# A change to a kernel

A Trainium2 kernel in Tile. Each change is traced through the code before it is run; then its result is given, and at the end why.

## The inputs

From the reference program:

~~~python
D_MODEL = 1024
BATCH = 1
SEQ = 1024
DEPTH = 2
GRID_W = 64
CTX_LEN = 256
W_A = 256
H_A = 4
DH_A = 64
HGRN_CHUNK = 16
W_B = 384
H_B = 4
DH_B = 96
MLSTM_CHUNK = 64
W_C = 384
H_C = 6
DH_C = 64
WIN_ROWS = 8
WIN_COLS = 16
W_MIX = W_A + W_B + W_C
ROPE_BASE = 10000.0
EPS = 1e-6
SPLITS = (('a_q', W_A), ('a_ff', W_A), ('a_fb', W_A), ('a_i', W_A), ('a_z', W_A),
          ('b_q', W_B), ('b_k', W_B), ('b_v', W_B), ('b_o', W_B), ('b_z', W_B), ('b_g', 4 * H_B),
          ('c_q', W_C), ('c_k', W_C), ('c_v', W_C), ('c_z', W_C))
P_IN = 5 * W_A + 5 * W_B + 4 * H_B + 4 * W_C
kernel_name = 'hybrid_hgrn2_mlstm_natten_block'
_drawn_inputs = setup_inputs
def setup_inputs(seed: int = 0) -> dict:
    key = jax.random.key(seed)
    ks = jax.random.split(key, 16)
    nrm = jax.random.normal
    f32 = jnp.float32
    gate_b = jnp.concatenate([0.1 * nrm(ks[12], (DEPTH, 2, H_B), f32),
                              3.0 + 0.5 * nrm(ks[13], (DEPTH, 2, H_B), f32)], axis=1)
    return {
        'x': nrm(ks[0], (BATCH, SEQ, D_MODEL), f32),
        'c': nrm(ks[1], (BATCH, D_MODEL), f32),
        'ctx': nrm(ks[2], (BATCH, CTX_LEN, D_MODEL), f32),
        'c_ctx': nrm(ks[3], (D_MODEL,), f32),
        'w_mod': 0.5 * D_MODEL ** -0.5 * nrm(ks[4], (DEPTH, D_MODEL, 3 * D_MODEL), f32),
        'b_mod': 0.02 * nrm(ks[5], (DEPTH, 3 * D_MODEL), f32),
        'g_pre': 1.0 + 0.02 * nrm(ks[6], (DEPTH, D_MODEL), f32),
        'g_post': 1.0 + 0.02 * nrm(ks[7], (DEPTH, D_MODEL), f32),
        'w_in': D_MODEL ** -0.5 * nrm(ks[8], (DEPTH, D_MODEL, P_IN), f32),
        'w_out': W_MIX ** -0.5 * nrm(ks[9], (DEPTH, W_MIX, D_MODEL), f32),
        'hgrn_lb': 0.5 * nrm(ks[10], (DEPTH, 2, W_A), f32),
        'hgrn_gn': 1.0 + 0.02 * nrm(ks[11], (DEPTH, W_A), f32),
        'mlstm_gate_b': gate_b,
        'mlstm_gn': 1.0 + 0.02 * nrm(ks[14], (DEPTH, W_B), f32),
        'na_rpb': 0.02 * nrm(ks[15], (DEPTH, H_C, 2 * WIN_ROWS - 1, 2 * WIN_COLS - 1), f32),
    }
def setup_inputs(seed=0):
    import zlib
    import numpy as np
    out = dict(_drawn_inputs(seed))
    spreads = {}
    factors = {'g_pre': 3.484,
     'g_post': 6.747,
     'hgrn_lb': 4.275,
     'hgrn_gn': 8.0,
     'mlstm_gn': 8.0,
     'na_rpb': 8.0}
    for name, (base, spread) in spreads.items():
        noise = np.random.default_rng([zlib.crc32(name.encode()), seed]).standard_normal(out[name].shape)
        drawn = base * np.exp(spread * noise) if base else spread * noise
        out[name] = __import__('jax').numpy.asarray(drawn.astype(out[name].dtype))
    for name, factor in factors.items():
        out[name] = (out[name] * factor).astype(out[name].dtype)
    return out
~~~

## The kernel

This version passes the check below. Parts that the changes do not touch are left out, as marked.

~~~python
import math
from itertools import zip_longest
from contextlib import ExitStack, nullcontext
import numpy as np
import concourse.bass as bass
import concourse.tile as tile
from concourse import mybir
F32 = mybir.dt.float32
F32R = mybir.dt.float32r
U8 = mybir.dt.uint8
BF16 = mybir.dt.bfloat16
AF = mybir.ActivationFunctionType
ALU = mybir.AluOpType
PSUM = bass.MemoryType.PSUM
DRAM = bass.MemoryType.DRAM
P = 128
D = 1024
KD = 8
T = 1024
TC = 256
TA = T + TC
PR = 4000
NT = TA // P
NCX = TC // P
LA = 64
NCH = TA // LA
# ... lines 27 to 30 left out
HB, DB = 4, 96
HA, DA = 4, 64
HC, DC = 6, 64
LEVELS = (1, 2, 4, 8, 16, 32)
KC0 = (0, 8, 24, 40)
KCW = (24, 32, 32, 24)
NWIN = 12 * 32
WW = 608
MT = 36
ORDER = ("p0 p1 v q0 p2 f0 f1 p3 q1 f2 f3 G0 G1 e0 G2 c0 d0 G3 e1 G4 c1 d1 e2 G5 c2 d2 G6 G7 W",) * 2
ORDER = ORDER[0] + "".join(f" o{t}" for t in range(10)), ORDER[1] + "".join(f" o{t}" for t in range(2, 10))
PC0 = 50
HG = [sum(1 << 3 * k + g for g in range(3) for k in range(8) if c[g] >> k & 1) for c in ((0, 127, 85), (0, 255, 85))]
PB = 2
S0 = 3
# ... lines 46 to 52 stand in the diff
    with ctx:
        _build(ctx, tc, nc, I, out, dbg, upto)
def _build(ctx, tc, nc, I, out, dbg, upto):
    pool = lambda name, bufs, **k: ctx.enter_context(tc.tile_pool(name=name, bufs=bufs, **k))
    cst = pool("cst", 1)
    sm = pool("sm", 2)
    wp = pool("wp", 7)
    hxp = pool("hxp", 1)
    wk = pool("wk", 1)
    pp = pool("pp", 2, space=PSUM)
    pb = pool("pb", 2, space=PSUM)
    pm = pool("pm", 2, space=PSUM)
    dr = pool("dr", 1, space=DRAM)
    V, A, G, PE = nc.vector, nc.scalar, nc.gpsimd, nc.tensor
    def wt(i, shape, name, dtype=F32):
        return wk.tile(shape, dtype, tag=f"s{i}", name=name)
    def wpt(tag, name, dtype=F32):
        return wp.tile([P, WW], dtype, tag=tag, name=name, bufs={"wh": 7, "wl": 6, "wr": 2}[tag])
    def tqt(name, n=512):
        return sm.tile([P, n], F32, tag="tq", name=name, bufs=3)
    def ahead(n):
        return tc.high_priority(offset=n) if n else nullcontext()
    x1d = dr.tile([TA, D], F32, name="x1d")
    yTd = [dr.tile([D, TA], F32, name=f"yTd{l}") for l in range(2)]
    gTd = [dr.tile([D, TA], F32, name=f"gTd{l}") for l in range(2)]
    ggd = [dr.tile([KD, 2, P], F32, name=f"ggd{l}") for l in range(2)]
    qsd = [dr.tile([2 * P, TA], F32, name=f"qsd{l}") for l in range(2)]
    fsd = [dr.tile([2, HA, P, TA], F32, name=f"fsd{l}") for l in range(2)]
    vsd = [dr.tile([2, P, NT, P], F32, name=f"vsd{l}") for l in range(2)]
    rwd = [dr.tile([8, TA], F32, name=f"rwd{l}") for l in range(2)]
    acd = [dr.tile([8, NT], F32, name=f"acd{l}") for l in range(2)]
    def x_src(l, t):
        if l == 0:
            return I["ctx"][t * P:(t + 1) * P] if t < NCX else I["x"][(t - NCX) * P:(t - NCX + 1) * P]
# ... lines 87 to 89 left out
    def load_x(l, t):
        x = wt(XS[l][t], [P, D], f"xi{l}_{t}")
# ... lines 92 to 94 left out
    nc.sync.dma_start(ident, I["ident"])
    mhalf = cst.tile([P, 32], F32, name="mhalf")
    V.memset(mhalf, -0.5)
    ones = cst.tile([P, LA], F32, name="ones")
# ... lines 99 to 102 left out
    nc.sync.dma_start(cc, I["cc"])
    cth = sm.tile([P, KD, 2], F32, name="cth", bufs=1)
    A.activation(cth, cc, AF.Tanh, scale=0.5)
    V.scalar_tensor_tensor(cc, cth, 1.0, cc, op0=ALU.add, op1=ALU.mult)
    V.tensor_scalar(cc, cc, 0.5, None, op0=ALU.mult)
# ... lines 108 to 115 left out
    lmask = cst.tile([P, len(LEVELS), LA], U8, name="lmask")
    gbr = cst.tile([MT, 2, 2], F32, name="gbr")
    gnc = cst.tile([P, 2, KD], F32, name="gnc")
    nc.sync.dma_start(lbt, I["lb"])
# ... lines 120 to 123 left out
    V.memset(lk[:, 0], -math.log(2.0))
# ... lines 125 to 127 left out
    A.activation(sp, sp, AF.Ln, bias=1.0)
    V.scalar_tensor_tensor(sp, dd, 0.0, sp, op0=ALU.min, op1=ALU.subtract)
    V.tensor_tensor(dd, sp, dd, op=ALU.subtract)
    V.tensor_scalar(lk[:, 1], dd, -math.log(2.0), None, op0=ALU.add)
# ... lines 132 to 134 left out
    def constants():
        nc.sync.dma_start(rot0, I["rot0"])
        nc.sync.dma_start(rot1, I["rot1"])
        t = tqt("lmaskf")[:, 0:len(LEVELS) * LA].rearrange("p (l t) -> p l t", t=LA)
        nc.sync.dma_start(t, I["lmask"])
        V.tensor_copy(lmask, t)
        nc.sync.dma_start(gbr, I["gate_b"])
        V.memset(gnc[:, :, 5:KD], 0.5)
        nc.sync.dma_start(gnc[:, :, 0:5], I["gn"])
# ... lines 144 to 146 left out
    for l in range(2):
        mv.append(cst.tile([P, 2, KD, 2], F32, name=f"mv{l}"))
        gm.append(cst.tile([P, KD, 2], F32, name=f"gm{l}"))
# ... lines 150 to 152 left out
        A.activation(dst, src, AF.Identity, bias=bmod[:, l, j:j + 1], scale=gpp[:, l, s - 1, k:k + 1] if s else 1.0)
    def gate_row(l):
        ps = pm.tile([P, 512], F32, tag="pm", name=f"gmps{l}")
        PE.transpose(ps[0:2 * KD, 0:P], gm[l].rearrange("p k w -> p (k w)"), ident)
        gr = sm.tile([2 * KD, P], F32, tag="On", name=f"gr{l}", bufs=1)
        V.tensor_copy(gr, ps[0:2 * KD, 0:P])
        nc.sync.dma_start(ggd[l].rearrange("k w c -> (k w) c"), gr)
    def silu_row(dst, th):
        A.activation(th, dst, AF.Tanh, scale=0.5)
        V.scalar_tensor_tensor(dst, th, 1.0, dst, op0=ALU.add, op1=ALU.mult)
        V.tensor_scalar(dst, dst, 0.5, None, op0=ALU.mult)
    def dots(dst, w, rows, junk):
        for i, r in enumerate(rows):
            V.tensor_tensor_reduce(out=junk, in0=w, in1=r, scale=1.0, scalar=0.0, op0=ALU.mult, op1=ALU.add, accum_out=dst[:, i:i + 1])
    rest = [(0, 16 + k) for k in range(KD)] + [(1, j) for j in range(3 * KD)]
    part = cst.tile([P, 2, len(rest), 2], F32, name="part")
    RQ = 256
    def rest_steps():
        for i0 in range(0, D, RQ):
            s = slice(i0, i0 + RQ)
            rows = sm.tile([P, 2, RQ], F32, tag="tg", name=f"crows{i0}", bufs=1)
# ... lines 174 to 184 stand in the diff
                if i0:
                    V.tensor_tensor(part[:, 0, n:n + 2], part[:, 0, n:n + 2], part[:, 1, n:n + 2], op=ALU.add)
                if i0 + RQ == D:
                    for m in range(n, n + 2):
                        mod_done(l, rest[m][1], part[:, 0, m])
                yield
    steps = rest_steps()
    pace = [0.0, math.inf]
    def spare(n):
        for _ in range(n):
            next(steps, None)
    def rstd_of(ssum, n, scale, eps, name):
# ... lines 197 to 202 left out
    def norm(l, t, x):
        if l == 0:
            junk = pb.tile([P, D], F32, tag="pb", name=f"xj{l}_{t}") if t < 6 else wt(10, [P, D], f"xj{l}_{t}")
# ... lines 206 to 208 left out
    class Hx:
        def __init__(self, l, xns):
            self.l, self.xns, self.parts = l, xns, {}
        def tiles(self, k):
            if k not in self.parts:
                self.parts[k] = [hxp.tile([P, TA], F32R, tag=f"h{c}{k}", name=f"h{c}{self.l}_{k}") for c in "hl"]
# ... lines 215 to 217 left out
        def transposes(self, k, t0, n, ps=None):
            if ps is None:
                nm = f"hxps{self.l}_{t0}_{k}"
                ps = pb.tile([P, D], F32, tag="pb", name=nm) if n > 4 or k % 2 else pm.tile([P, 512], F32, tag="pm", name=nm)
# ... lines 222 to 224 left out
        def spread(self, k, t0, n, ps=None):
# ... lines 226 to 230 left out
            sc, sh = mv[l][:, 1, k, w:w + 1], mv[l][:, 0, k, w:w + 1]
            for c0 in range(0, n * P, 512):
                N = min(512, n * P - c0)
                s = slice(t0 * P + c0, t0 * P + c0 + N)
                nm = f"hf{l}_{t0}_{c0}_{k}"
                if t0 == 0:
                    fu = tqt(nm)
                elif k % 2:
                    fu = wk.tile([P, 5, P], F32, tag=f"h{k // 2 % 2}", name=nm).rearrange("p a b -> p (a b)")
                else:
                    fu = sm.tile([P, NWIN + TC], F32, tag="RB", name=nm)
                A.activation(fu[:, :N], ps[:, c0:c0 + N], AF.Identity, scale=sc, bias=sh)
                V.tensor_copy(hh[:, s], fu[:, :N])
                (G if HG[l] >> k * 3 + TG.index((t0, n)) & 1 else V).tensor_tensor(hl[:, s], fu[:, :N], hh[:, s].bitcast(F32), op=ALU.subtract)
        def spreads(self, k):
            nm = f"hxps{self.l}_0_{k}"
            if k % 2:
                ps = pb.tile([P, D], F32, tag="pb", name=nm)
                pss = [ps[:, 0:512], ps[:, 512:D]]
            else:
                pss = [pm.tile([P, 512], F32, tag="pm", name=f"{nm}_{i}") for i in range(2)]
            for g, ps in zip(TG, pss):
                self.transposes(k, *g, ps)
            for g, ps in zip(TG, pss):
                self.spread(k, *g, ps)
    ev = [EV]
    clk = [0.0]
    def mm(out, lhsT, rhs, start=True, stop=True):
        n = math.prod(rhs.shape[1:])
# ... lines 260 to 267 left out
    def split(raw, wh, wl, eng=None):
        A.activation(wh, raw, AF.Copy)
        (eng or G).tensor_tensor(wl, raw, wh.bitcast(F32), op=ALU.subtract)
    pre = {}
    def load_w(slab, per, n, name, first=False):
        ws = []
        for i in range(KD // per):
            wl = wpt("wl", f"wl{name}_{i}", F32R)
            wh = wpt("wh", f"wh{name}_{i}", F32R)
            raw = (sm.tile([P, NWIN + TC], F32, tag="RB", name=f"wr{name}_{i}") if first and i > 1
                   else wpt("wr", f"wr{name}_{i}"))
            nc.sync.dma_start(raw[:, :per * n], slab[:, i * per * n:(i + 1) * per * n])
            split(raw[:, :per * n], wh[:, :per * n], wl[:, :per * n])
            for j in range(per):
                ws.append((wh[:, j * n:(j + 1) * n], wl[:, j * n:(j + 1) * n]))
        return ws
    def cm_group(hx, ws, t0, N, m, name):
        hh, hl = hx
        ps = pp.tile([P, 512], F32, tag="pp", name=f"pp{name}_{t0}")
        s = slice(t0, t0 + N)
        for k in range(KD):
            wh, wl = ws[k]
            mm(ps[:m, :N], wh, hh[k][:, s], k == 0, False)
            mm(ps[:m, :N], wh, hl[k][:, s], False, False)
            mm(ps[:m, :N], wl, hh[k][:, s], False, k == KD - 1)
            yield
        return ps
    def proj_cm(hx, slab, groups, evac, name, m=P):
        ws = load_w(slab, 4, m, name)
        for (t0, N) in groups:
            ps = yield from cm_group(hx, ws, t0, N, m, name)
            with ahead(ev[0]):
                evac(t0, N, ps)
    def proj_tm(hx, slab, n, tiles, evac, name, lead=None, side=iter(())):
        def step(ps, t, c0, c1, k):
            s = slice(t * P, (t + 1) * P)
            hh, hl = hx.parts[k]
            wh, wl = ws[k]
            mm(ps[:, c0:c1], hh[:, s], wh[:, c0:c1], k == 0, False)
            mm(ps[:, c0:c1], hh[:, s], wl[:, c0:c1], False, False)
            mm(ps[:, c0:c1], hl[:, s], wh[:, c0:c1], False, k == KD - 1)
        pst = lambda t: pp.tile([P, 512], F32, tag="pp", name=f"pp{name}_{t}")
        ws = pre.pop(name, None) or load_w(slab, 2, n, name, lead is not None)
        if lead:
# ... lines 312 to 317 left out
            for ps, t, _, _ in two:
                with ahead(ev[0]):
# ... lines 320 to 323 left out
                    ps2 = pb.tile([P, 1024], F32, tag="pb", name=f"pp{name}_2")
# ... lines 325 to 341 left out
        for t0, N in (LATG if l == 1 else ALLG):
# ... lines 343 to 358 left out
    S, done, at = {}, set(), {}
    def lockstep(gens, width):
        todo, ready = list(gens), {}
        while todo or ready:
            while todo and len(ready) < width:
                ready[todo.pop(0)] = clk[0]
            g = min(ready, key=ready.get)
            if ready[g] > clk[0]:
                yield ready[g] - clk[0]
            lag = next(g, None)
            if lag is None:
                del ready[g]
            else:
                ready[g] = clk[0] + lag
    late = []
    def flushing(gen):
        for lag in gen:
            while late and clk[0] >= late[0][0]:
                late.pop(0)[1]()
            yield lag
# ... lines 379 to 406 left out
                    "W": lambda: out_weights(l), "o": lambda: out_tile(l, i)}[k]()
# ... lines 408 to 426 left out
    def mlstm_gates(l):
# ... lines 428 to 431 left out
        for t0, n in TG:
            ps = pm.tile([P, 512], F32, tag="pm", name=f"gct{l}_{t0}")
# ... lines 434 to 446 left out
        A.activation(t1, t1, AF.Ln, bias=1.0)
        lf = fg
        V.scalar_tensor_tensor(lf, fg, 0.0, t1, op0=ALU.min, op1=ALU.subtract)
        f, w = slice(0, 4), slice(32, 36)
        V.tensor_tensor_scan(b, rst, lf, 0.0, op0=ALU.mult, op1=ALU.add)
        V.tensor_tensor_scan(b[w][:, ::-1], rst[w][:, ::-1], lf[w][:, ::-1], 0.0, op0=ALU.mult, op1=ALU.add)
        V.tensor_tensor_scan(m, lf, ig, 0.0, op0=ALU.add, op1=ALU.max)
# ... lines 454 to 466 left out
        V.tensor_tensor(dM, bL, mE, op=ALU.subtract)
        V.tensor_tensor(aC, dM, mP, op=ALU.add)
        A.activation(aC, aC, AF.Exp)
        g = ig
        V.tensor_tensor(g, ig, b, op=ALU.subtract)
        V.tensor_tensor(b, b, m, op=ALU.subtract)
        E = t1
# ... lines 474 to 478 left out
        A.activation(m, m, AF.Exp, scale=-1.0)
# ... lines 480 to 486 left out
            ps = pm.tile([P, 512], F32, tag="pm", name=f"gcp{l}_{i}")
# ... lines 488 to 522 left out
    def lead0(hx):
        xs, ws = hx.xns, []
        def load(b):
            for q in range(4):
                ws.append(hxp.tile([P, D], F32, tag=f"h{'hl'[q % 2]}{2 * b + q // 2}", name=f"wm0_{b}_{q}"))
            for q in (2, 0, 3, 1):
                nc.sync.dma_start(ws[4 * b + q], I["w_first"][b, q])
        def mod_row(b):
            n = D // 4
            ps = pm.tile([P, 512], F32, tag="pm", name=f"modr{b}")
# ... lines 533 to 539 left out
            ps = pm.tile([P, 512], F32, tag="pm", name=f"modt{b}")
# ... lines 541 to 560 left out
            ps = pb.tile([P, D], F32, tag="pb", name=f"crow{w}")
# ... lines 562 to 573 left out
        for b in range(4):
            for g, pool_, w in ((TG[0], pm, 256), (TG[1], pb, 512)):
                ps = pool_.tile([P, 2 * w], F32, tag=pool_.name, name=f"hxps0_{g[0]}_{b}")
                pss = [hx.transposes(2 * b + i, *g, ps[:, w * i:w * i + w]) for i in range(2)]
# ... lines 578 to 598 left out
        Q, K, _ = S["p", h]
        for j, X in enumerate((K, Q)):
# ... lines 601 to 610 left out
    def mlstm_decay(l, h):
# ... lines 612 to 614 left out
        for d in range(2):
# ... lines 616 to 622 left out
            D.append(w)
    def mlstm_head(l, h):
# ... lines 625 to 628 left out
        (_, ewcol, emcol, ecol), ab = S["g"]
        if ("rot", h) not in S:
# ... lines 631 to 633 left out
        D = S["D", h]
        qT = wt(7, [DB, TA], f"qT{l}_{h}")
        kT = wt(8, [DB, TA], f"kT{l}_{h}")
        for t0, n in TG:
            if t0 < y0:
                continue
            for X, dst, sc in ((Q, qT, DB ** -0.5), (K, kT, 1.0)):
                ps = pm.tile([P, 512], F32, tag="pm", name=f"qkT{l}_{h}_{t0}_{sc == 1.0}")
                for t in range(t0, t0 + n):
                    tr(ps[0:DB, (t - t0) * P:(t - t0 + 1) * P], X[:, t, :])
                A.activation(dst[:, t0 * P:(t0 + n) * P], ps[0:DB, :n * P], AF.Copy, scale=sc)
            yield WAIT["qkT"]
        Cs = [wt(9 + i, [DB, NT // 2, 2, DB + 2], f"Cs{l}_{h}_{i}") for i in range(2)]
# ... lines 647 to 650 left out
        nxt = dict(zip(ORDB, ORDB[1:]))
        for c in range(NT):
            vw = wk.tile([P, 2, DB + 2], F32, tag=f"h{c % 2}", name=f"vw{l}_{h}_{c}")
            V.tensor_tensor(vw[:, :, 0:W1], Vx[:, c, None, 0:W1].to_broadcast([P, 2, W1]),
                            ewcol[:, c, :, h:h + 1].to_broadcast([P, 2, W1]), op=ALU.mult)
            ps = pm.tile([P, 512], F32, tag="pm", name=f"ups{l}_{h}_{c}")
# ... lines 657 to 666 left out
        for c, nx in zip(ORDB[1:], ORDB[2:]):
            V.scalar_tensor_tensor(C(nx, 1), C(c, 1), ab[0:DB, HB + h, c:c + 1], C(nx, 1), op0=ALU.mult, op1=ALU.add)
        for t0, n in TG:
            if t0 < y0:
                continue
            ps = pm.tile([P, 512], F32, tag="pm", name=f"st{l}_{h}_{t0}")
# ... lines 673 to 679 left out
        def rotate_next():
            if h + 1 < HB and f"p{h + 1}" in done and ("rot", h + 1) not in S:
                S["rot", h + 1] = True
                mlstm_rotary(l, h + 1)
        rotate_next()
        if h == HB - 1:
            for u in ("q0", "f0"):
                yield u
            hgrn_load(l, 0)
        H = wt(par, [P, NT, DB], f"H{l}_{h}")
        ssq = sm.tile([P, NT], F32, tag="ssq", name=f"ssq{l}_{h}")
        def store(t0, c1):
            n = (c1 - t0) * P
            ps = pm.tile([P, 512], F32, tag="pm", name=f"yBp{l}_{h}_{t0}")
            for t in range(t0, c1):
                tr(ps[0:DB, (t - t0) * P:(t - t0 + 1) * P], H[:, t, :])
            yT = tqt(f"yB{l}_{h}_{t0}")[0:DB, 0:n]
            A.activation(yT, ps[0:DB, 0:n], AF.Copy)
            nc.sync.dma_start(yTd[l][256 + h * DB:256 + (h + 1) * DB, t0 * P:c1 * P], yT)
            if c1 == NT:
                done.add(f"b{h}")
        for c0 in range(y0, NT, 2):
            ps = pb.tile([P, 1024], F32, tag="pb", name=f"ov{l}_{h}_{c0}")
            o = ps.rearrange("p (c x d v) -> p c x d v", c=2, x=2, d=2)[:, :, :, :, 0:W1]
            nu = sm.tile([P, 2, 2, DB + 2], F32, tag="RB", name=f"nu{l}_{h}_{c0}")
# ... lines 705 to 725 left out
            if c1 in (2, 6, 10):
                late.append((clk[0] + WAIT["yB"], lambda t0=max(c1 - 4, 0), c1=c1: store(t0, c1)))
            rotate_next()
            yield WAIT["ov"]
        if h + 1 < HB:
            mlstm_decay(l, h + 1)
            if ("rot", h + 1) not in S:
                yield f"p{h + 1}"
                rotate_next()
                yield WAIT["rot"]
    def hgrn_v(l, hx):
        def evac_v(t, ps):
            v = tqt(f"av{l}_{t}")
            A.activation(v[:, 0:256], ps[:, 0:256], AF.Copy)
            nc.sync.dma_start(vsd[l].rearrange("i p t c -> p t i c")[:, t], v[:, 0:256].rearrange("p (i c) -> p i c", i=2))
        yield from proj_tm(hx, I["wA"][l], 256, [(t, 0, 256) for t in range(NT)], evac_v, f"Av{l}")
    def hgrn_q(l, p, hx):
# ... lines 743 to 747 left out
        yield from proj_cm(hx, I["wcm"][l, 4 + p], LATG if l == 1 else ALLG, evac_q, f"Aq{l}_{p}")
    def hgrn_f(l, h, hx):
        nm = f"{l}_{h}"
        def evac_f(t0, N, ps):
            s = slice(t0, t0 + N)
            th, e = [tqt(f"{n_}{nm}_{t0}") for n_ in ("ft", "fe")]
            A.activation(th[:, :N], ps[:, :N], AF.Tanh, scale=0.5)
            A.activation(e[:, :N], th[:, :N], AF.Abs)
            A.activation(ps[:, :N], ps[:, :N], AF.Relu)
            A.activation(ps[:, :N], ps[:, :N], AF.Exp, scale=-1.0, bias=lk[:, l, h:h + 1])
            V.scalar_tensor_tensor(e[:, :N], e[:, :N], 1.0, ps[:, :N], op0=ALU.add, op1=ALU.mult)
            V.tensor_scalar(th[:, :N], th[:, :N], fa[:, l, h:h + 1], fb[:, l, h:h + 1], op0=ALU.mult, op1=ALU.add)
# ... lines 760 to 770 stand in the diff
            G.memset(KQ[w, 0:tok0], 0.0)
            G.memset(QK[f, 0:tok0], 0.0)
        nc.sync.dma_start(KQ[f], fsd[l][0, h, 0:64])
        nc.sync.dma_start(QK[w], fsd[l][0, h, 64:128])
        nc.sync.dma_start(KQ[w, tok0:], q)
        nc.sync.dma_start(QK[f, tok0:], q)
        nc.sync.dma_start(FG, fsd[l][1, h])
    def hgrn_head(l, h):
        last = l == 1
        y0 = NCX if last else 0
        tok0 = y0 * P
        f, w = slice(0, 64), slice(64, 128)
# ... lines 783 to 794 stand in the diff
                cs = slice((2 * t + e) * LA, (2 * t + e + 1) * LA)
                o = 512 * d + (t - y0) * LA // 2
                mm(ps[64 * e:64 * e + 64, o:o + LA // 2].rearrange("p (n m) -> p n m", m=m), (KQ, QK)[d][(f, w)[d], cs],
                   (QK, KQ)[d][(f, w)[d], cs].rearrange("p (n s m) -> p n s m", s=2, m=m)[:, :, 1 - d, :])
            for d in range(2):
# ... lines 800 to 814 stand in the diff
            ta, tb = [vw(FG, s_)[:, :, 0:1] for s_ in range(2)]
            for X, s_, d in ((KQ, 0, tb), (QK, 1, ta)):
                x = vw(X, s_)
                V.tensor_tensor(x, x, d.to_broadcast([P, TA // (2 * m), m]), op=ALU.mult)
            V.tensor_tensor(ta, ta, tb, op=ALU.mult)
            yield WAIT["gr"]
# ... lines 821 to 827 stand in the diff
                for ps, X, r in zip(pss, (KQ, QK), (f, w)):
                    tr(ps[:, t * LA:(t + 1) * LA], X[r, (t0 + t) * P:(t0 + t + 1) * P], r)
            for ps, r in zip(pss, (f, w)):
# ... lines 831 to 837 stand in the diff
        orders = (list(range(NCH)), [3, 2, 1, 0] + list(range(NCH - 1, 3, -1)))
        for t0, n in ((0, 2), (2, 8)):
            ups = {}
            if not t0:
                while clk[0] < at.get("upc", 0.0):
                    yield at["upc"] - clk[0]
                at["upc"] = clk[0] + WAIT["upc"]
            if t0:
                ps = pb.tile([P, 1024], F32, tag="pb", name=f"up{nm}_{t0}")
                banks = [ps[:, 0:512], ps[:, 512:1024]]
            else:
                banks = [pm.tile([P, 512], F32, tag="pm", name=f"up{nm}_{t0}_{e}") for e in range(2)]
            for t in range(n):
                for e in range(2):
                    r = slice(64 * e, 64 * e + 64)
                    ups[2 * (t0 + t) + e] = u = banks[e][:, t * LA:(t + 1) * LA]
                    mm(u, kt[r, t0 + t, :], Vt[r, t0 + t, hs])
            for j in range(2 * t0, min(2 * (t0 + n), NCH - 1)):
                for r, o in ((f, orders[0]), (w, orders[1])):
                    c, nx = o[j], o[j + 1]
                    if j == 0:
                        V.tensor_copy(Sx[r, nx, :], ups[c][r])
                    else:
                        V.scalar_tensor_tensor(Sx[r, nx, :], Sx[r, c, :], dec[r, c:c + 1], ups[c][r], op0=ALU.mult, op1=ALU.add)
            yield WAIT["up"] if t0 else WAIT["upc"]
# ... lines 863 to 869 stand in the diff
                continue
            ps = pm.tile([P, 512], F32, tag="pm", name=f"op{nm}_{t0}")
            for part in range(2):
                if part and t0:
                    yield WAIT["st"]
                for t in range(t0, t0 + n):
                    for e in range(2):
                        c = 2 * t + e
                        es = slice(64 * e, 64 * e + 64)
                        o = ps[es, (t - t0) * 64:(t - t0 + 1) * 64]
                        if part:
                            mm(o, QK[:, c * LA:(c + 1) * LA], Sx[:, c, :], False, t == t0 + n - 1)
# ... lines 882 to 888 stand in the diff
        n = NT - y0
        SQ = wt((11, 3)[p], [P, NT, P], f"SQA{l}_{p}")
        G.tensor_tensor(SQ[:, y0:], O2[:, y0:], O2[:, y0:], op=ALU.mult)
        ssq = sm.tile([P, 2 * NT], F32, tag="ssqA", name=f"ssqA{l}_{p}")
        V.tensor_reduce(ssq[:, 2 * y0:], SQ[:, y0:].rearrange("p t (h v) -> p (t h) v", v=64), axis=mybir.AxisListType.X, op=ALU.add)
        r = rstd_of(ssq[:, 2 * y0:], 2 * n, 1.0 / DA, 256.0 * EPS, f"A{l}_{p}")
        O2v = O2[:, y0:].rearrange("p t (h v) -> p (t h) v", v=64)
        V.tensor_tensor(O2v, O2v, r[:, :, None].to_broadcast([P, 2 * n, 64]), op=ALU.mult)
        yT = wt((11, 3)[p], [P, TA], f"yTA{l}_{p}")
        yield WAIT["yA"]
        for t0, nn in TG:
            if t0 < y0:
                continue
            ps = pm.tile([P, 512], F32, tag="pm", name=f"yAp{l}_{p}_{t0}")
            for t in range(t0, t0 + nn):
                tr(ps[:, (t - t0) * P:(t - t0 + 1) * P], O2[:, t, :])
            A.activation(yT[:, t0 * P:(t0 + nn) * P], ps[:, :nn * P], AF.Copy)
        nc.sync.dma_start(yTd[l][p * P:(p + 1) * P, tok0:], yT[:, tok0:])
        done.add(f"A{p}")
    CWID = sum(KCW)
    CO = [TC + 8 * sum(KCW[:i]) for i in range(4)]
    VS = ((1, 2, 11, 12),) * 3
    HS = [slice(64 * i, 64 * i + 64) for i in range(2)]
    def natten_k(l, p, hx):
        kh, kl = [wt((0, 8)[i], [P, TA], f"ck{l}_{p}_{i}", F32R) for i in range(2)]
# ... lines 914 to 917 left out
        yield from proj_cm(hx, I["wcm"][l, 6 + 3 * p + 1], ALLG, evk, f"Ck{l}_{p}")
        S["k", p] = kh, kl
    def natten_v(l, p, hx):
        cv = S["cv", p] = [wt((4, 5)[i], [P, TC + 8 * CWID], f"cv{l}_{p}_{i}") for i in range(2)]
        def evv(t0, N, ps):
# ... lines 923 to 926 left out
            for cb, w in enumerate(KCW):
                dst = cv[t0 // 768][:, CO[cb]:CO[cb] + 8 * w].rearrange("p (r c) -> p r c", c=w)
                (V.tensor_copy if cb % 2 else lambda o_, i_: A.activation(o_, i_, AF.Copy))(dst, src[:, :, KC0[cb]:KC0[cb] + w])
        yield from proj_cm(hx, I["wcm"][l, 6 + 3 * p + 2], ALLG, evv, f"Cv{l}_{p}")
    def natten_q(l, p, hx):
        qs = [wt((6, 7)[i], [P, TA], f"cq{l}_{p}_{i}", F32R) for i in range(2)]
        def evq(t0, N, ps):
# ... lines 934 to 942 left out
            done.add(f"d{p}_{(t0 - TC) // 512 if t0 else None}")
        S["q", p] = qs
        yield from proj_cm(hx, I["wcm"][l, 6 + 3 * p + 0], LATG if l == 1 else ALLG, evq, f"Cq{l}_{p}")
    def natten_vt(l, p):
        cv = S["cv", p]
        VTt = S["vt", p] = [wt(i, [P, 5, 2, 2, DC], f"VT{l}_{p}_{i}", F32R) for i in VS[p]]
        for i, cbs in ((0, None), (0, (0, 3)), (0, (1, 2)), (1, (0, 3)), (1, (1, 2))):
            ps = pm.tile([P, 512], F32, tag="pm", name=f"vtp{l}_{p}_{i}_{cbs}")
            w = 4 * KCW[cbs[0]] if cbs else P
            o = [CO[cb] + m * w for cb in cbs for m in range(2)] if cbs else [0, P]
            if i and cbs[0] == 0:
                yield WAIT["vtp"]
            for m, o_ in enumerate(o):
# ... lines 956 to 964 left out
        done.add(f"vt{p}")
    def natten_pair(l, p):
        last = l == 1
        (kh, kl), (qh, ql), VTt = S["k", p], S["q", p], S["vt", p]
        lat = lambda a: a[:, TC:].rearrange("p (r c) -> p r c", c=GRID)
        yCs = {}
        if p == 2:
            S["yC"] = wt(4, [P, TA], f"yC{l}")
        dst = yTd[l][640 + p * P:640 + (p + 1) * P]
        win = lambda cb, rg: VTt[2 * (rg // 2) + (cb in (1, 2))][:, 2 * (cb >= 2) + rg % 2]
        class Block:
            def __init__(self, rb, cb):
                self.rb, self.cb, self.nm = rb, cb, f"{l}_{p}_{rb}_{cb}"
                q0 = cb * P if rb is None else TC + 512 * rb + P * cb
                self.q = slice(q0, q0 + P)
                self.w = 0 if rb is None else KCW[cb]
                self.nk, self.wk4 = 12 * self.w, 4 * self.w
            def scores(self):
                nm, nk, rb, cb = self.nm, self.nk, self.rb, self.cb
                self.S2, bias, self.ps = [], [], []
                ps = self.ps
                for i in range(2):
                    self.S2.append(wk.tile([P, 5 * P], F32, tag=f"h{i}", name=f"S2{nm}_{i}"))
                    bias.append(sm.tile([P, NWIN + TC], F32, tag="RB", name=f"bias{nm}_{i}") if nk else None)
                    if nk:
                        nc.sync.dma_start(bias[i][:, 0:nk + TC], I["rpb"][l, 2 * p + i, 3 * rb + (0, 1, 1, 2)[cb], :, 0:nk + TC])
                    ps.append(pb.tile([P, 1024], F32, tag="pb", name=f"sc{nm}_{i}"))
                for a, k, st, sp in ((qh, kh, True, False), (qh, kl, False, False), (ql, kh, False, True)):
                    for i, hs in enumerate(HS):
                        mm(ps[i][:, 512:512 + TC], a[hs, self.q], k[hs, 0:TC], st, sp)
                    for i, hs in enumerate(HS if nk else ()):
                        mm(ps[i][:, 512 - nk:512], a[hs, self.q], lat(k)[hs, 4 * rb:4 * rb + 12, KC0[cb]:KC0[cb] + self.w], st, sp)
                nmx = sm.tile([P, 2], F32, tag="nmx", name="nmx" + nm, bufs=4)
                den = sm.tile([P, 2], F32, tag="den", name="den" + nm, bufs=4)
                for i, S2 in enumerate(self.S2):
# ... lines 1000 to 1010 left out
            def context(self):
                ps = pm.tile([P, 512], F32, tag="pm", name="tc" + self.nm)
                self.Pc = wt(3, [P, 4, 2, P], "Pc" + self.nm, F32R)
# ... lines 1014 to 1017 left out
            def window(self, i):
                if not self.nk:
                    return
                ps = pm.tile([P, 512], F32, tag="pm", name=f"tw{self.nm}_{i}")
                self.Pw.append(wt((10, 9)[i], [P, 3, 2, P], f"Pw{self.nm}_{i}", F32R))
# ... lines 1023 to 1025 left out
            def values(self, nxt):
# ... lines 1027 to 1029 left out
                else:
                    pv = pm.tile([P, 512], F32, tag="pm", name="pv" + self.nm)
# ... lines 1032 to 1084 left out
    def out_weights(l):
# ... lines 1086 to 1106 left out
        for w in range(2 if l == 0 else 1):
            if w:
                g = [sm.tile([P, 512], F32, tag="tg", name=f"gg{l}_{w}_0", bufs=1), wpt("wh", f"gg{l}_{w}_1")[:, 0:512]]
# ... lines 1110 to 1113 left out
            S["gg"].append(g)
        at["W"] = clk[0] + WAIT["W"]
        return
        yield
    def out_prep(l, t):
# ... lines 1119 to 1121 left out
        yl = hxp.tile([P, KD, P], F32R, tag="hl7", name=f"yl{l}_{t}") if t % 2 else wt(5, [P, KD, P], f"yl{l}_{t}", F32R)
        for s in range(2):
            gr = wpt("wl", f"ygr{l}_{t}_{s}")[:, 0:512].rearrange("p (k t) -> p k t", t=P)
            yr = wpt("wr", f"yr{l}_{t}_{s}")[:, 0:512].rearrange("p (k t) -> p k t", t=P)
            n = 4 - s
            nc.sync.dma_start(gr, kp(gTd[l])[:, 4 * s:4 * s + 4, ts_])
            nc.sync.dma_start(yr[:, 0:n], kp(yTd[l])[:, 4 * s:4 * s + n, ts_])
            V.tensor_tensor(gr[:, 0:n], gr[:, 0:n], yr[:, 0:n], op=ALU.mult)
            h, w = yh[:, 4 * s:4 * s + n], yl[:, 4 * s:4 * s + n]
            A.activation(h, gr[:, 0:n], AF.Copy)
            G.tensor_tensor(w, gr[:, 0:n], h.bitcast(F32), op=ALU.subtract)
        if l == 0 and "n2" in done:
            xo = wt(XS[1][t], [P, D], f"xo{l}_{t}")
            xs = [xo[:, 0:512], xo[:, 512:D]]
        else:
            xo = None
            xs = [wpt("wh", f"xo{l}_{t}_{s}")[:, 0:512] for s in range(2)]
        for s in range(2):
            nc.sync.dma_start(xs[s], x_src(l, t)[:, s * 512:(s + 1) * 512])
        S["o", t] = yh, yl, gr, xs, xo
        at[f"t{t}"] = clk[0] + WAIT["prep"]
        done.add(f"t{t}")
    def out_tile(l, t):
        y0 = NCX if l == 1 else 0
        blk = f"y{None if t < NCX else (t - NCX) // 4}"
        yield "W"
        yield f"t{t}"
        yh, yl, gr, xs, xo = S["o", t]
        while l == 0 and "n2" in done and reload:
# ... lines 1151 to 1155 left out
        ps = [pp.tile([P, 512], F32, tag="pp", name=f"u{l}_{t}_{s}") for s in range(2)] if t == y0 else [None] * 2
        if lead:
            u = pb.tile([P, 1024], F32, tag="pb", name=f"u{l}_{t}")
            ps = [u[:, 0:512], u[:, 512:1024]]
        def mms(s, k, part):
            a, i = ((yh, 0), (yh, 1), (yl, 0))[part]
            c0 = 0
            for w, o, n in S["runs"](k, i, s):
                mm(ps[s][:, c0:c0 + n], a[:, k], w[:, o:o + n], st[s], sp[s] == 3 * KD - 1)
                c0 += n
            st[s] = False
            sp[s] += 1
        st, sp = [True, True], [0, 0]
        def fin():
            V.tensor_tensor(gr[:, 3], gr[:, 3], S["yC"][:, t * P:(t + 1) * P], op=ALU.mult)
            A.activation(yh[:, 7], gr[:, 3], AF.Copy)
            V.tensor_tensor(yl[:, 7], gr[:, 3], yh[:, 7].bitcast(F32), op=ALU.subtract)
# ... lines 1173 to 1180 left out
        if t == y0:
            at["f"] = clk[0] + 1.0
            done.add("f")
            yield "f"
        if lead:
            pre["B1_0"] = load_w(I["wB0"][1], 2, 3 * DB + 4 * HB, "B1_0", True)
            for k in range(KD):
                for s in range(2):
                    for part in range(3):
                        mms(s, k, part)
                    if s:
                        while 2 * len(nhx.parts) + 1 < 8 * (k + 1) // 5 and len(nhx.parts) < KD - 2:
                            nhx.spreads(len(nhx.parts))
                    yield
        w = [wpt("wl", f"oz{l}_{t}_{s}")[:, 0:512] for s in range(2)]
        ss = sm.tile([P, 2], F32, tag="ss", name=f"oss{l}_{t}")
        for s in range(2):
# ... lines 1198 to 1211 left out
            with ahead(ev[0]):
# ... lines 1213 to 1225 left out
        if l == 0:
            V.tensor_tensor(ssx[:, t:t + 1], s2[:, 0:1], s2[:, 1:2], op=ALU.add)
            if xo is None:
                reload.append(t)
            else:
                nhx.xns[t] = xo
                norm(1, t, xo)
    nhx, reload = Hx(1, [None] * NT), []
    for l in range(2):
        hx = nhx if l else Hx(0, [])
        at.clear()
        S.clear()
        done.clear()
        pace[:] = [6.0, clk[0] + PC0 if l == 0 else math.inf]
        def mixers():
            yield "p0"
# ... lines 1242 to 1258 stand in the diff
            for p in range(3):
                yield f"e{p}"
                if p == 0:
                    yield from hgrn_norm(l, 1)
                yield from natten_vt(l, p)
                yield f"c{p}"
                if p == 2 and l == 0:
                    spare(1000)
                    gate_row(0)
                    gate_row(1)
                if p == 2:
                    done.add("gg")
                yield from natten_pair(l, p)
        with tc.manual_schedule(engines={mybir.EngineType.PE}):
            drive(mixers(), ORDER[l].split())
        if dbg and l == 0:
# ... lines 1275 to 1277 left out
            dbg("yT", yTd[0])
# ... lines 1279 to 1281 left out
def layout(inputs):
# ... lines 1283 to 1288 left out
    wm = f("w_mod").reshape(2, D, 3 * KD, P)
    o["w_mod"] = np.ascontiguousarray(wm.transpose(0, 2, 3, 1))
    wf = np.empty((4, 4, P, D), np.float32)
    for b in range(4):
        cols = wm[0, :, KD + 2 * b:KD + 2 * b + 2]
        wf[b, :2] = cols.reshape(2, 4, P, -1).transpose(0, 2, 1, 3).reshape(2, P, D)
        wf[b, 2:] = o["w_mod"][0, 2 * b:2 * b + 2]
# ... lines 1296 to 1307 left out
    wk = w.reshape(2, KD, P, cur)
    def pick(cols):
        return np.ascontiguousarray(wk[:, :, :, cols].transpose(0, 2, 1, 3))
# ... lines 1311 to 1333 left out
    for rb in range(2):
        for ty, cb in enumerate((0, 1, 3)):
# ... lines 1336 to 1350 left out
    for pos in (t // GRID, t % GRID):
        ang = pos.astype(np.float32)[:, None] * inv[None, :]
        tab.append(np.stack([np.cos(ang), np.sin(ang)]).astype(np.float32))
    o["rot0"] = np.ascontiguousarray(tab[0].reshape(2, 8, P, 24).transpose(2, 0, 1, 3))
    o["rot1"] = np.ascontiguousarray(tab[1].reshape(2, 8, P, 24)[:, 0].transpose(1, 0, 2))
    s_, t_ = (ar(P) % LA)[:, None], ar(LA)[None, :]
    lm = np.stack([(s_ // (2 * m) == t_ // (2 * m)) & (s_ // m != t_ // m) for m in LEVELS], axis=1).astype(np.float32)
    o["lmask"] = lm
    rb_ = np.ones((MT, TA), np.float32)
# ... lines 1360 to 1363 left out
def kernel(**inputs):
    import concourse.bacc as bacc
    from concourse.bass_utils import run_bass_kernel_spmd
# ... lines 1367 to 1374 left out
~~~

## The check

Each version is built for the chip and then run in the instruction-level simulator with its race detector on. The run must end, and the outputs must be finite and agree with the reference within bounds. A version can fail by a data race, a semaphore race, a deadlock, NaN or inf, wrong values, a read of memory that it has not written, or a refusal by the build. The simulator fills memory that was never written with NaN and refuses most reads of bytes that still belong to an earlier tile. Tile gives a tile its slot at its first write; tiles of one tag take their slots in the order in which the code first writes them, while other ready work may be reordered; a deadlock over slots is found when the kernel is built.

## Change 1, to the kernel above

~~~diff
--- before.py
+++ after.py
@@ -46,7 +46,7 @@
 SE = 2
 EV = 3500
 NEED = {"p2": ("b0",), "p3": ("b1",), "e0": ("A0",), "c0": ("o1",), "d0": ("o1",), "G4": ("o1",), "e1": ("vt0",), "c1": ("s0",), "d1": ("s0",), "e2": ("vt1",), "c2": ("s1",), "d2": ("s1",), "G7": ("s1",), "W": ("c2", "d2", "e2", "G7", "gg")} | {f"o{t}": ("W",) for t in range(10)}
-WAIT = {"gate": 28.0, "rot": 14.0, "qkT": 0.8, "ov": 1.4, "yB": 9.0, "load": 8.0, "gr": 4.0, "ktp": 1.5, "up": 8.0, "upc": 3.0, "yA": 9.0, "vtp": 0.5, "sc": 1.2, "sc0": 3.0, "t": 0.3, "pt": 1.2, "W": 8.0, "prep": 8.0, "st": 6.0, "y": 2.0}
+WAIT = {"gate": 28.0, "rot": 14.0, "qkT": 0.8, "ov": 1.4, "yB": 9.0, "load": 8.0, "gr": 4.0, "ktp": 1.5, "up": 8.0, "upc": 3.0, "yA": 9.0, "vtp": 0.5, "sc": 1.2, "sc0": 3.0, "t": 0.3, "pt": 1.2, "W": 8.0, "prep": 8.0, "gd": 4.0, "st": 6.0, "y": 2.0}
 def build(tc, I, out, dbg=None, upto="all"):
     nc = tc.nc
     ctx = ExitStack()
@@ -174,11 +174,18 @@
             for i in range(2):
                 nc.sync.dma_start(rows[:, i], I["crow"][i, s].unsqueeze(0).to_broadcast([P, RQ]))
                 silu_row(rows[:, i], tqt(f"chth{i0}_{i}", RQ))
+            ws = {}
+            def load(n):
+                l, j = rest[n]
+                w = wpt(("wh", "wl")[n // 2 % 2], f"wm{l}_{j}_{i0}")
+                ws[n] = w[:, 0:2 * RQ].rearrange("p (j c) -> p j c", j=2)
+                nc.sync.dma_start(ws[n], I["w_mod"][l, j:j + 2, :, s].rearrange("j p c -> p j c"))
+            load(0)
+            yield
             for n in range(0, len(rest), 2):
-                (l, j), _ = rest[n:n + 2]
-                w = wpt(("wh", "wl")[n // 2 % 2], f"wm{l}_{j}_{i0}")
-                w2 = w[:, 0:2 * RQ].rearrange("p (j c) -> p j c", j=2)
-                nc.sync.dma_start(w2, I["w_mod"][l, j:j + 2, :, s].rearrange("j p c -> p j c"))
+                if n + 2 < len(rest):
+                    load(n + 2)
+                l, w2 = rest[n][0], ws[n]
                 for m in range(n, n + 2):
                     junk = sm.tile([P, RQ], BF16, tag="On", name=f"dj{m}_{i0}", bufs=1)
                     dots(part[:, 1 if i0 else 0, m], w2[:, m - n], [rows[:, 0], rows[:, 1]], junk)
@@ -760,11 +767,11 @@
             nc.sync.dma_start(fsd[l][0, h, :, s], e[:, :N])
             nc.sync.dma_start(fsd[l][1, h, :, s], th[:, :N])
         yield from proj_cm(hx, I["wcm"][l, h], ALLG, evac_f, f"Af{nm}")
+    HSL = ((0, 1, 2), (6, 7, 8), (9, 12, 10), (6, 7, 8))
     def hgrn_load(l, h):
         tok0 = TC if l == 1 else 0
-        i = h % 2
         nm = f"{l}_{h}"
-        KQ, QK, FG = S["A", h] = [wt(6 * i + j, [P, TA], f"{n_}{nm}") for j, n_ in enumerate(("KQ", "QK", "FG"))]
+        KQ, QK, FG = S["A", h] = [wt(HSL[h][j], [P, TA], f"{n_}{nm}") for j, n_ in enumerate(("KQ", "QK", "FG"))]
         f, w = slice(0, 64), slice(64, 128)
         q = qsd[l][h * 64:(h + 1) * 64, tok0:]
         if tok0:
@@ -783,12 +790,11 @@
         nm = f"{l}_{h}"
         p, i = divmod(h, 2)
         hs = slice(64 * i, 64 * i + 64)
+        if p:
+            while not all(u in done for u in (f"q{p}", f"f{h}")) or i and f"x{h - 2}" not in done:
+                yield 1.0
+            hgrn_load(l, h)
         KQ, QK, FG = S["A", h]
-        AT = wk.tile([P, NT, LA], F32, tag=f"h{i}", name=f"AT{nm}")
-        if i == 0:
-            vt = wt((4, 3)[p], [P, NT, P], f"Vt{l}_{p}")
-            nc.sync.dma_start(vt, vsd[l][p])
-            S["V", p] = [vt]
         def gram(m, li):
             ps = pb.tile([P, 1024], F32, tag="pb", name=f"gr{nm}_{li}")
             for t, e, d in ((t, e, d ^ e) for t in range(y0, NT) for d in range(2) for e in range(2)):
@@ -800,15 +806,25 @@
                 v4 = lambda a: a.rearrange("p t (n s m) -> p t n s m", s=2, m=m)[:, :, :, 1 - d, :]
                 src = ps[:, 512 * d:512 * d + (NT - y0) * LA // 2].rearrange("p (t n m) -> p t n m", n=LA // (2 * m), m=m)
                 V.copy_predicated(v4(AT[:, y0:, :]), v4(lmask[:, li:li + 1, :].to_broadcast([P, NT - y0, LA])), src)
-        E = wt(((9, 12), (9, 10))[p][i], [P, TA], f"E{nm}")
+        if p:
+            yield WAIT["load"]
+        E = wt((3, 11, 3, 0)[h], [P, TA], f"E{nm}")
         V.tensor_tensor(E[:, tok0:], KQ[:, tok0:], QK[:, tok0:], op=ALU.mult)
+        for X, r in ((QK, f), (KQ, w)):
+            V.tensor_tensor(X[r, tok0:], X[r, tok0:], FG[r, tok0:], op=ALU.mult)
+        yield WAIT["gd"]
+        while p and f"x{h - 2}" not in done:
+            yield 1.0
+        AT = wk.tile([P, NT, LA], F32, tag=f"h{i}", name=f"AT{nm}")
         ps = pb.tile([P, 1024], F32, tag="pb", name=f"gd{nm}")
         for t in range(y0, NT):
             mm(ps[:, (t - y0) * LA:(t - y0 + 1) * LA], E[:, t * P:(t + 1) * P], ones)
         A.activation(AT[:, y0:, :], ps[:, 0:(NT - y0) * LA].rearrange("p (c t) -> p c t", t=LA), AF.Copy)
-        for X, r in ((QK, f), (KQ, w)):
-            V.tensor_tensor(X[r, tok0:], X[r, tok0:], FG[r, tok0:], op=ALU.mult)
-        yield WAIT["gr"]
+        if i == 0:
+            vt = wt((4, 3)[p], [P, NT, P], f"Vt{l}_{p}")
+            nc.sync.dma_start(vt, vsd[l][p])
+            S["V", p] = [vt]
+        yield 1.0
         for li, m in enumerate(LEVELS):
             gram(m, li)
             vw = lambda a, s_: a.rearrange("p (n s m) -> p n s m", s=2, m=m)[:, :, s_, :]
@@ -821,7 +837,7 @@
         done.add(f"g{h}")
         dec = sm.tile([P, NCH], F32, tag="dec", name=f"dec{nm}")
         V.tensor_copy(dec, FG[:, ::LA])
-        kt = wt(6 * i + 2, [P, NT, P], f"Kt{nm}")
+        kt = wt(HSL[h][2], [P, NT, P], f"Kt{nm}")
         for t0, n in ((0, 2), (2, 8)):
             pss = [pm.tile([P, 512], F32, tag="pm", name=f"ktp{nm}_{t0}_{d}") for d in range(2)]
             for t in range(n):
@@ -831,7 +847,7 @@
                 A.activation(kt[:, t0:t0 + n, r], ps[:, 0:n * LA].rearrange("p (t c) -> p t c", c=LA), AF.Copy)
             yield WAIT["ktp"]
         A.activation(QK[w, tok0:], KQ[w, tok0:], AF.Copy)
-        Sx = wt(6 * i, [P, NCH, LA], f"S{nm}")
+        Sx = wt(HSL[h][0], [P, NCH, LA], f"S{nm}")
         G.memset(Sx[f, 0, :], 0.0)
         G.memset(Sx[w, 3, :], 0.0)
         Vt = S["V", p][0]
@@ -863,7 +879,7 @@
         while f"g{h ^ 1}" not in done:
             yield 1.0
         if len(S["V", p]) == 1:
-            S["V", p].append(wt((5, 10)[p], [P, NT, P], f"O2{l}_{p}"))
+            S["V", p].append(wt((5, 1)[p], [P, NT, P], f"O2{l}_{p}"))
         Vt, O2 = S["V", p]
         for t0, n in ((0, 2), (2, 8)):
             if t0 < y0:
@@ -882,7 +898,10 @@
                         else:
                             mm(o, AT[es, t, :], Vt[es, t, hs], t == t0, False)
             A.activation(O2[:, t0:t0 + n, hs], ps[:, :n * 64].rearrange("p (t v) -> p t v", v=64), AF.Copy)
+        done.add(f"x{h}")
     def hgrn_norm(l, p):
+        while any(f"x{2 * p + i}" not in done for i in range(2)):
+            yield 1.0
         y0 = NCX if l == 1 else 0
         tok0 = y0 * P
         O2 = S["V", p][1]
@@ -1242,17 +1261,13 @@
             yield from mlstm_gates(l)
             for h in range(HB):
                 yield from flushing(mlstm_head(l, h))
-            for p in range(2):
-                for u in ("v", f"q{p}", f"f{2 * p}", f"f{2 * p + 1}"):
-                    yield u
-                if p:
-                    hgrn_load(l, 2)
-                hgrn_load(l, 2 * p + 1)
-                if not p:
-                    yield WAIT["load"]
-                pace[1] = math.inf
-                ev[0] = PR + 300
-                yield from flushing(lockstep([hgrn_norm(l, 0)] * p + [hgrn_head(l, 2 * p), hgrn_head(l, 2 * p + 1)], 2 + p))
+            for u in ("v", "q0", "f0", "f1"):
+                yield u
+            hgrn_load(l, 1)
+            yield WAIT["load"]
+            pace[1] = math.inf
+            ev[0] = PR + 300
+            yield from flushing(lockstep([hgrn_head(l, 0), hgrn_head(l, 1), hgrn_head(l, 2), hgrn_norm(l, 0), hgrn_head(l, 3)], 3))
             ev[0] = EV
             done.add("o1")
             pace[:] = 4.0, clk[0]
~~~

### Trace

1. The hunks, in order.
- `WAIT` gains `"gd": 4.0`, a pacing constant.
- `rest_steps`: the `w_mod` DMA runs one pair ahead, into tags `wh` (7 slots) and `wl` (6); one more `yield` per `i0`.
- `HSL` and `hgrn_load`: KQ, QK, FG of heads 0 to 3 go to s0,1,2 / s6,7,8 / s9,12,10 / s6,7,8.
- `hgrn_head` start: heads 2 and 3 poll `done` and load themselves; `AT` and `vt` move later.
- `E` goes to s3, s11, s3, s0. The FG multiplies move ahead of the `gd` matmuls; `AT` (h0/h1), `ps` (pb) and `vt` (s4/s3) follow a `yield`.
- `kt` uses `HSL[h][2]`, `Sx` uses `HSL[h][0]`.
- `O2` of pair 1 moves from s10 to s1.
- Flag `x{h}` is added; `hgrn_norm` polls it.
- `mixers`: one `lockstep` of width 3 over five generators.

2. `rest_steps` indices. `len(rest)` is 8 + 24 = 32. `load(0)` fetches `rest[0]`. Trip n=0 loads 2 and reads `ws[0]`; n=14 loads 16 and reads `ws[14]`; n=28 loads 30; n=30 fails `32 < 32` and reads `ws[30]`. `l` is `rest[n][0]`, the value the old unpacking gave. Every `ws[n]` is written under that name before `dots` reads it.

3. Does the held weight tile exhaust a tag? `load_w` takes `KD // per` tiles per tag: 2 for `proj_cm`, 4 for `proj_tm`. The peak that one projection needs is 4 + 1 = 5, against 6 and 7 slots. The step count rises from 64 to 68, and `spare(1000)` drains the generator before `gate_row` and before `done.add("gg")`, which `W` needs. `out_weights` therefore meets no held tile.

4. Does the trace-time schedule end? `ready` starts with heads 0, 1, 2. Head 2 polls `q1` and `f2`, then `x0`, and later `g3`. Heads 0 and 1 need only each other's `g`. The first to finish admits `hgrn_norm(l, 0)`, which polls `x0` and `x1`. Head 2 cannot finish without head 3, so the second to finish is the other of heads 0 and 1, and that admits head 3. Each poll yields 1.0, never `None`, so `lockstep` keeps the generator. `q1 f2 f3` stand in `ORDER` before `e0`, the first unit with an HGRN need. `drive` is left out; the printed `f"p{h + 1}" in done` shows unit names entering `done`. No printed wait is circular.

5. Tag s3, in write order: `E0`, `E2`, `Vt1`, `SQA1`, `yTA1`. `E0` is written in the first step of head 0 and last read by the `gd0` matmuls, resumed 4.0 later. `E2` comes at least `WAIT["load"]` = 8.0 after head 2's first step, and `min(ready)` resumes head 0 first. So `gd0` precedes it in code. `E2` is last read by `gd2`, and `vt = wt((4, 3)[p]...)` now stands below those matmuls. `Vt1` is first read in the `up` matmuls of head 2. Head 3 reads `S["V", 1]` only after 8.0 + 4.0 + 1.0 + six `gr` waits, while head 2 passes its `x0` poll within 1.0 of that flag. The chain is acyclic on PE.

6. Tags h0 and h1. `AT2` needs the slot of `AT0`, whose last reader is `mm(o, AT[es, t, :], ...)`. The poll `while p and f"x{h - 2}" not in done` sits above the `pb` tile and the `gd` matmuls, so no PSUM slot is held while h0 is awaited, and all PE readers of `AT0` are earlier in the manual PE order. `AT3` is behind `x1` in the same way. `gram` names `AT` as a closure and is first called after the assignment.

7. The remaining tags.
- s6,7,8 for head 3: the load is behind `i and f"x{h - 2}" not in done`, so `Sx1`, `QK1` and `Kt1` have all their readers issued.
- s0 for `E3`: `Sx0` is last read in head 0, finished by step 4.
- s1 for `O2` of pair 1: `QK0` is last read by `mm(o, QK[...], Sx...)` of head 0. The next s1 tile is `VT` in `natten_vt`, issued after `hgrn_norm(l, 1)` has transposed `O2`.
- s9, s12, s10 for head 2: the old `E` tiles left s9 and s12; `Cs` in s9 and s10 belongs to the finished mLSTM head. `Kt2` follows FG in s10 after `dec` is copied; `Sx2` follows KQ in s9 after `A.activation(QK[w...], KQ[w...])`.
- s11: `E1`, then `SQA0`, which is behind `x1`.
- `e0` writes s4 and s5 after `A0`; `c0` and `d0` write s0, s8, s6, s7 after `o1`.
No tile here is needed by PE ahead of the release of its predecessor.

8. Can `E0` or `E1` collide with `H` of mLSTM head 3? `par` is left out, so `H` may sit in s3 or s11. Its last `store` is queued in `late` at clk + 9.0. After that come `WAIT["ov"]` 1.4 and `WAIT["load"]` 8.0, a total of 9.4. The first steps of heads 0 and 1 write `E` before `flushing` sees a lag, so an `E` write may await the release of `H`. That release needs the `tr` calls of `store`. They are issued at the first lag of `lockstep`, since 9.4 ≥ 9.0, while the `gd` matmuls come only after `yield WAIT["gd"]`. On PE the transposes precede the first reader of `E`, and they depend on nothing written after `E`. The new `yield` closes this case whichever slot `par` names, provided `drive` advances `clk` by the yielded lag.

9. Values. `E = KQ * QK` is still written above the in-place multiplies by FG, and Tile tracks that write-after-read on VectorE. The `gd` matmuls read only `E` and `ones`, so moving the multiplies ahead changes no operand. In layer 1 `E[:, 256:]` is written and `t` runs 2 to 9, columns 256 to 1279. Both SBUF inputs of each `tensor_tensor` use the same slice `r`, which meets the same-start rule that the Trainium skill gives in VectorE: DVE Perf Modes. The DRAM reads of `qsd`, `fsd` for head 2 follow `q1`, `f2`; for head 3, `q1`, `f3`; `vsd` follows `"v"`, still yielded in `mixers`.

10. Removed block. The old loop's waits on `q1`, `f2`, `f3` reappear as polls. The end of the first `lockstep`, which ordered the norm after pair 0, is replaced by the `x` flags, added below the last `O2` write. `done.clear()` resets them per layer, and `hgrn_norm(l, 1)` finds `x2` and `x3` set.

11. Space and PSUM. Every moved tile is 1280 × 4 = 5120 bytes per partition; s1, s3, s9, s10, s11 and s12 each held a tile of that size before, as did s0. Nothing grows. Each `pb` tile of `gd` is written and evacuated inside one step, so three heads do not hold more than before.

12. Weighing. No fault is certain. The possible one is a slot deadlock at build, through an unseen user of s3, s11, s10 or s12, or through `drive`. The riskiest new access is the write of `E` into s3/s11 while a deferred `store` is pending, closed by `yield WAIT["gd"]`; next is `E2` against `Vt1`, closed by the move of `vt` below the matmuls. The version should pass.

Verdict before the run: it passes the check (chance of passing: 74 in 100).

### Result

The version deadlocked.

~~~text
DeadlockException: Deadlock detected!
Tile crows768_7781 (needed by I-7782, InstDMACopy from kernel.py::175) is waiting for a slot of tag 'tg' of pool 'sm' (bufs=1); all of that tag's slots are held by crows512_4177.
Tile bias0_0_0_1_0_7526 (needed by I-7527, InstDMACopy from kernel.py::1009) is waiting for a slot of tag 'RB' of pool 'sm' (bufs=2); all of that tag's slots are held by bias0_0_0_0_0_7428, bias0_0_0_0_1_7432.
Tile S0_3_6823 (needed by I-6824, InstMemset from kernel.py::851) is waiting for a slot of tag 's6' of pool 'wk' (bufs=1); all of that tag's slots are held by KQ0_3_5880.
Tile whCq0_0_0_7254 (needed by I-7257, InstActivation from kernel.py::276) is waiting for a slot of tag 'wh' of pool 'wp' (bufs=7); all of that tag's slots are held by whCk0_0_0_7076, whCk0_0_1_7082, whGo0_3_0_6675, whGo0_3_1_6681, whGz0_3_0_6687, whGz0_3_1_6693, wm1_8_512_7154.
Tile wm1_6_512_7121 (needed by I-7122, InstDMACopy from kernel.py::182) is waiting for a slot of tag 'wl' of pool 'wp' (bufs=6); all of that tag's slots are held by wlCk0_0_0_7075, wlCk0_0_1_7081, wlGo0_3_0_6674, wlGo0_3_1_6680, wlGz0_3_0_6686, wlGz0_3_1_6692.
Tile wrCv0_1_0_7511 (needed by I-7512, InstDMACopy from kernel.py::286) is waiting for a slot of tag 'wr' of pool 'wp' (bufs=2); all of that tag's slots are held by wrCq0_0_0_7255, wrCq0_0_1_7261.
Tile ktp0_3_2_1_6784 (needed by I-6786, InstMatmult from kernel.py::274) is waiting for a slot of tag 'pm' of pool 'pm' (bufs=2); all of that tag's slots are held by ktp0_3_2_0_6783, op0_2_2_6766.
If the tiles on a line above must be live at the same time, raise bufs= for their tag or give some of them another tag.
  line 1386, in kernel: with tile.TileContext(nc, schedule_with_timeline_sim=True) as tc:
~~~

## Trying a fix

Pool `pm` has two slots. The message has `ktp0_3_2_1` waiting while `ktp0_3_2_0` and `op0_2_2` hold them. Head 3 sets `g3`, issues its first `ktp` pair and yields 1.5. Head 2, which polls `g3` every 1.0, issues part 0 of `op0_2_2` and yields `WAIT["st"]`, 6.0. Head 3's second pair therefore precedes part 1 in the manual PE order, and part 1 must finish before `op0_2_2` is released. The staggered five-generator `lockstep` set this off; step 11 counted only `pb`. Head 3's `up` pair at `t0 == 0` takes two `pm` slots as well. A repair must keep `op` behind both. Moving `g{h}` below that pair does so without a larger pool; the other lines of the message wait downstream.

~~~diff
--- before.py
+++ after.py
@@ -835,5 +835,4 @@
             V.tensor_tensor(ta, ta, tb, op=ALU.mult)
             yield WAIT["gr"]
-        done.add(f"g{h}")
         dec = sm.tile([P, NCH], F32, tag="dec", name=f"dec{nm}")
         V.tensor_copy(dec, FG[:, ::LA])
@@ -876,4 +875,5 @@
                     else:
                         V.scalar_tensor_tensor(Sx[r, nx, :], Sx[r, c, :], dec[r, c:c + 1], ups[c][r], op0=ALU.mult, op1=ALU.add)
+            done.add(f"g{h}")
             yield WAIT["up"] if t0 else WAIT["upc"]
         while f"g{h ^ 1}" not in done:
~~~

When `g3` appears, head 3 has issued every paired `pm` use; its next `up` tile is in `pb`. Head 3 then yields 3.0 and 8.0 before its own `op`, beyond head 2's 6.0 hold. Both flags are set before either poll, so no wait becomes circular, and heads 0 and 1 should keep their order. No tile grows. The remaining risk is a later fault hidden behind this one, in slots reused by natten or in layer 1. Chance of passing: 80 in 100.

The patched version passed the check.

The run confirms that `op` behind the partner's `ktp` and `up` pairs builds and passes the check; the patched version was not run on a chip. The patch cures the fault for the check, giving up the overlap of head 2's `op` with those pairs. "A repair must keep `op` behind both" is too strong: issuing both `op` parts in one step, without the `WAIT["st"]` yield, would also end the hold, but that was not run. The comparison of 3.0 and 8.0 with 6.0 assumes that `drive`, which is left out, advances `clk` by the yielded lag. "Both flags are set before either poll" is false: each head sets its own before its own poll.

## Why change 1 failed

TensorE keeps code order under `tc.manual_schedule`, and a slot is freed only after its tile's last access; both rules decide the case. In the earlier kernel heads 2 and 3 started together, and after a head's last `ktp` pair waits of 1.5, 3.0 and 8.0 came before its first `op` tile. That was pacing: the old `g{h ^ 1}` poll did not cover the partner's pairs.

On a chip. The build stops while the instructions are being ordered, so no program exists and nothing reaches a chip.

The trace in hindsight. No step visited tag `pm`. Step 11 closed PSUM with "Each `pb` tile of `gd` is written and evacuated inside one step, so three heads do not hold more than before". The first half is true, but the conclusion is false for `pm`: the step checked one tag and assumed the unchanged PSUM users were safe under the new interleaving.

Step 4 found that head 3 enters only after heads 0 and 1 finish, while head 2 is in `ready` from the start. It asked whether the polls end, not which stages now overlap.

The printed code showed the conflict: the `op` tile is held across a yield, `pss` fills two tiles before either copy, and in the failing version `done.add(f"g{h}")` stood above that loop. Step 10 listed what replaced the old loop but missed that the loop also started heads 2 and 3 together, which nothing replaces.

Step 12 was therefore false: it placed a possible slot deadlock only in unseen users of s3, s11, s10 and s12 or in `drive`, ranked the write of `E` as the riskiest new access, and concluded that the version should pass.

To carry over. When a change shifts the relative timing of generators that share a manually ordered TensorE stream, list per PSUM tag every tile held across a `yield` and every step that fills several tiles before evacuating one. Compare the sum with `bufs` for each overlap that no flag excludes, unchanged lines included.
